# A change to a kernel

A Trainium2 kernel in Tile for eight cores. Each change is traced through the code before it is run; then its result is given, and at the end why.

## The inputs

From the reference program:

~~~python
D_MODEL = 2048
BATCH = 1
SEQ = 512
DEPTH = 1
GRID_W = 64
NA_HEADS = 16
NA_HEAD_DIM = 64
NA_WIDTH = NA_HEADS * NA_HEAD_DIM
NA_WIN_ROWS = 8
NA_WIN_COLS = 16
NA_QBLOCK_COLS = 16
NA_KBLOCK_COLS = NA_QBLOCK_COLS + NA_WIN_COLS
ML_HEADS = 4
ML_HEAD_DIM = 256
ML_WIDTH = ML_HEADS * ML_HEAD_DIM
ML_CHUNK = 128
CONV_WIDTH = 3
D_FF = 5504
LN_EPS = 1e-5
NEG_BIG = -1e30
DEEPNORM_ALPHA = (2 * DEPTH) ** 0.25
DEEPNORM_BETA = (8 * DEPTH) ** -0.25
IN_SIZES = (3 * NA_WIDTH, ML_WIDTH, ML_WIDTH, ML_WIDTH, ML_WIDTH, 4 * ML_HEADS, 2 * D_MODEL)
IN_WIDTH = sum(IN_SIZES)
IN_SPLIT_POINTS = tuple(int(v) for v in np.cumsum(IN_SIZES)[:-1])
kernel_name = "hybrid_natten_mlstm_convglu_deepnorm"
_drawn_inputs = setup_float32
def setup_float32(seed: int = 0) -> dict:
    key = jax.random.key(0)
    ks = jax.random.split(key, 20)
    f32 = jnp.float32
    nrm = lambda k, shape, sc: jax.random.normal(k, shape, f32) * sc
    L = DEPTH
    return {
        "x": nrm(ks[0], (BATCH, SEQ, D_MODEL), 1.0),
        "w_in": nrm(ks[1], (L, D_MODEL, IN_WIDTH), D_MODEL ** -0.5),
        "na_rpb": nrm(ks[2], (L, NA_HEADS, 2 * NA_WIN_ROWS - 1, 2 * NA_WIN_COLS - 1), 0.1),
        "ml_conv_w": nrm(ks[3], (L, CONV_WIDTH, 2 * ML_WIDTH), CONV_WIDTH ** -0.5),
        "ml_conv_b": nrm(ks[4], (L, 2 * ML_WIDTH), 0.02),
        "ml_igate_b": nrm(ks[5], (L, 2 * ML_HEADS), 0.1),
        "ml_fgate_b": jnp.linspace(3.0, 6.0, 2 * ML_HEADS, dtype=f32)[None, :] + nrm(ks[6], (L, 2 * ML_HEADS), 0.1),
        "ml_norm_w": 1.0 + nrm(ks[7], (L, ML_WIDTH), 0.1),
        "w_branch_na": nrm(ks[8], (L, NA_WIDTH, D_MODEL), NA_WIDTH ** -0.5),
        "w_branch_ml": nrm(ks[9], (L, ML_WIDTH, D_MODEL), ML_WIDTH ** -0.5),
        "w_out": nrm(ks[10], (L, D_MODEL, D_MODEL), D_MODEL ** -0.5 * DEEPNORM_BETA),
        "ln1_g": 1.0 + nrm(ks[11], (L, D_MODEL), 0.1),
        "ln1_b": nrm(ks[12], (L, D_MODEL), 0.02),
        "ffn_w_up": nrm(ks[13], (L, D_MODEL, 2 * D_FF), D_MODEL ** -0.5),
        "ffn_conv_w": nrm(ks[14], (L, CONV_WIDTH, D_FF), CONV_WIDTH ** -0.5),
        "ffn_conv_b": nrm(ks[15], (L, D_FF), 0.02),
        "ffn_w_down": nrm(ks[16], (L, D_FF, D_MODEL), D_FF ** -0.5 * DEEPNORM_BETA),
        "ln2_g": 1.0 + nrm(ks[17], (L, D_MODEL), 0.1),
        "ln2_b": nrm(ks[18], (L, D_MODEL), 0.02),
    }
def setup_float32(seed=0):
    import zlib
    import numpy as np
    out = dict(_drawn_inputs(seed))
    spreads = {}
    factors = {'na_rpb': 8.0,
     'ml_conv_b': 8.0,
     'ml_igate_b': 46.005,
     'ml_norm_w': 3.755,
     'ln1_b': 2.775,
     'ffn_conv_b': 8.0,
     'ln2_b': 2.856}
    for name, (base, spread) in spreads.items():
        noise = np.random.default_rng([zlib.crc32(name.encode()), seed]).standard_normal(out[name].shape)
        drawn = base * np.exp(spread * noise) if base else spread * noise
        out[name] = __import__('jax').numpy.asarray(drawn.astype(out[name].dtype))
    for name, factor in factors.items():
        out[name] = (out[name] * factor).astype(out[name].dtype)
    return out
def setup_inputs():
    return {k: jnp.asarray(v).astype(jnp.bfloat16) for k, v in setup_float32(0).items()}
~~~

## The kernel

This version passes the check below.

~~~python
import concourse.bass as bass
from concourse import mybir
from concourse.libnrt import PhysicalAddress
from concourse.kernels.custom_comms.operand import DstId, remote_transfer
from concourse.kernels.custom_comms.subchip_allgather import plan
BF = mybir.dt.bfloat16
F32 = mybir.dt.float32
A = mybir.ActivationFunctionType
OP = mybir.AluOpType
X = mybir.AxisListType.X
ds = bass.ds
GROUPS = [list(range(8))]
ALPHA = 2.0 ** 0.25
EPS = 1e-5
NEG = -1e30
def input_shard_spec():
    C = ("core_a", "core_b", "hbm")
    return {
        "na_rpb": (None, C, None, None),
        "w_branch_na": (None, None, C),
        "w_branch_ml": (None, None, C),
        "w_out": (None, C, None),
        "ffn_conv_w": (None, None, C),
        "ffn_conv_b": (None, C),
        "ffn_w_down": (None, C, None),
    }
def kernel(tc, ins, outs):
    nc = tc.nc
    V, S, G, T, SP = nc.vector, nc.scalar, nc.gpsimd, nc.tensor, nc.sync
    from contextlib import ExitStack
    ctx = ExitStack()
    with ctx:
        ET = mybir.EngineType
        ctx.enter_context(tc.manual_schedule(engines={ET.PE, ET.SP, ET.DVE, ET.Activation}))
        wp = ctx.enter_context(tc.sbuf_pool(name="wp", bufs=1))
        ps = ctx.enter_context(tc.psum_pool(name="ps", bufs=6))
        ptp = ctx.enter_context(tc.psum_pool(name="pt", bufs=2))
        dp = ctx.enter_context(tc.tile_pool(name="dr", bufs=1, space=bass.MemoryType.DRAM))
        def mm_tile(shape, dt=F32):
            return ps.tile(shape, dt, name="mm", tag="mm")
        def tp_tile(shape, dt=F32):
            return ptp.tile(shape, dt, name="tp", tag="tp")
        def after(later, earlier):
            tc.add_manual_dep(later.ins, earlier.ins.name,
                              mybir.DependencyInfo(mybir.DependencyClass.Sync, mybir.DependencyReason.DATA), reason="pace")
        sent = []
        def hold(nm):
            if sent:
                tc.hold_ready_signals(GROUPS, sent[-1], stream=nm)
        pair_plan = plan(2, 0)
        assert pair_plan == plan(2, 1)
        def pair_gather(dst, src, nm):
            with tc.collective(replica_groups=GROUPS, shared_outs=[dst[:]], sems=1, stream=nm) as cc:
                for arm in tc.SwitchCoreId([ET.Pool], n=128):
                    me = pair_plan[arm.pa.phys]
                    cc.remote_dma_fused([
                        remote_transfer(dst_ids=[DstId(rid=to.rid, pnc=to.pnc)], dma_engine_mask=w.engines,
                                        remote_sem=cc.sems[0].sem, src=src, dst=dst[:, me.rank])
                        for w in me.writes for to in [PhysicalAddress.from_phys(w.dst)]])
                cc.wait_inc(cc.sems[0], 16, acquire=[dst[:]])
        wz = wp.tile([128, 512], BF, name="wz")
        V.memset(wz[:].bitcast(F32), 0.0)
        wz2 = wp.tile([1, 2], BF, name="wz2")
        identf = wp.tile([128, 128], F32, name="identf")
        V.memset(identf[:], 0.0)
        G.affine_select(out=identf[:], in_=identf[:], pattern=[[-1, 128]], compare_op=OP.not_equal, fill=1.0, base=0, channel_multiplier=1)
        identb = wp.tile([128, 128], BF, name="identb")
        idc = V.tensor_copy(identb[:], identf[:])
        x_d = ins["x"][0]
        xr = wp.tile([128, 4, 2048], BF, name="xr", tag="bigA")
        xv = x_d.rearrange("(c p) d -> p c d", p=128)
        for a, b in ((0, 256), (256, 512), (512, 1024), (1024, 1536), (1536, 2048)):
            if a == 0:
                x_ld = []
            x_ld.append(S.dma_start(out=xr[:, :, a:b], in_=xv[:, :, a:b]))
            if a == 1024:
                after(x_ld[-1], idc)
        pid = SP.partition_id()
        win = ins["w_in"][0].rearrange("(k p) n -> p k n", p=128)
        w_qk = wp.tile([128, 16, 256], BF, name="w_qk", tag="w8")
        qkcol = 3072 + 256 * (pid // 2) + 1024 * (pid % 2)
        rows = wp.tile([34, 128], BF, name="rows")
        G.memset(rows[:], 0.0)
        chbase = 256 * (pid // 2) + 1024 * (pid % 2)
        for a, b in ((0, 4), (4, 10)):
            SP.dma_start(out=w_qk[:, a:b], in_=win[:, a:b, ds(qkcol, 256)])
        SP.dma_start(out=rows[0:6, :], in_=ins["ml_conv_w"][0].rearrange("i n -> i n")[:, ds(chbase, 256)].rearrange("i (j p) -> i j p", p=128))
        SP.dma_start(out=rows[6:8, :], in_=ins["ml_conv_b"][0:1, ds(chbase, 256)].rearrange("o (j p) -> (o j) p", p=128))
        SP.dma_start(out=w_qk[:, 10:16], in_=win[:, 10:16, ds(qkcol, 256)])
        w_vg = wp.tile([128, 16, 132], BF, name="w_vg", tag="w4")
        flying, gate = [], []
        def load(out, in_):
            ld = SP.dma_start(out=out, in_=in_)
            if gate:
                after(ld, gate.pop())
            if len(flying) >= 3:
                after(ld, flying[-3])
            flying.append(ld)
            return ld
        gate.append(x_ld[3])
        load(w_vg[:, :, 0:128], win[:, :, ds(5120 + pid * 128, 128)])
        w_g16 = wp.tile([128, 16, 16], BF, name="w_g16")
        SP.dma_start(out=w_g16[:], in_=win[:, :, 7168:7184])
        gb16 = wp.tile([1, 16], BF, name="gb16")
        SP.dma_start(out=gb16[:, 0:8], in_=ins["ml_igate_b"][0:1, :])
        SP.dma_start(out=gb16[:, 8:16], in_=ins["ml_fgate_b"][0:1, :])
        w_na = wp.tile([128, 3, 16, 128], BF, name="w_na", tag="w12")
        w_o = wp.tile([128, 16, 256], BF, name="w_o", tag="wo8")
        def load_na(n):
            for i in range(2):
                load(w_na[:, n, 8 * i:8 * i + 8], win[:, 8 * i:8 * i + 8, ds(n * 1024 + pid * 128, 128)])
        load_na(1)
        load_na(0)
        zp = wp.tile([1, 64], BF, name="zp")
        G.memset(zp[:], 0.0)
        rpd = dp.tile([1, 992], BF, name="rpd")
        G.dma_start(out=rpd[:, 0:16], in_=zp[:, 0:16])
        G.dma_start(out=rpd[:, 946:992], in_=zp[:, 0:46])
        G.dma_start(out=rpd[:, 16:946], in_=ins["na_rpb"][0].rearrange("h a b -> (h a b)").rearrange("(o n) -> o n", o=1))
        m16 = wp.tile([16, 3, 32], BF, name="m16")
        G.memset(m16[:], 0.0)
        G.affine_select(out=m16[:, 0], in_=m16[:, 0], pattern=[[1, 32]], compare_op=OP.is_ge, fill=NEG, base=-7, channel_multiplier=1)
        G.affine_select(out=m16[:, 0, 16:32], in_=m16[:, 0, 16:32], pattern=[[-1, 16]], compare_op=OP.is_gt, fill=NEG, base=15 + 8 - 16, channel_multiplier=-1)
        G.affine_select(out=m16[:, 1], in_=m16[:, 1], pattern=[[1, 32]], compare_op=OP.is_ge, fill=NEG, base=-15, channel_multiplier=1)
        G.affine_select(out=m16[:, 1], in_=m16[:, 1], pattern=[[-1, 32]], compare_op=OP.is_gt, fill=NEG, base=15 + 16, channel_multiplier=-1)
        G.affine_select(out=m16[:, 2, 0:16], in_=m16[:, 2, 0:16], pattern=[[1, 16]], compare_op=OP.is_ge, fill=NEG, base=-15 - 8, channel_multiplier=1)
        G.affine_select(out=m16[:, 2], in_=m16[:, 2], pattern=[[-1, 32]], compare_op=OP.is_gt, fill=NEG, base=15 + 24, channel_multiplier=-1)
        Tb = wp.tile([16, 3, 30, 32], BF, name="Tb", tag="t12")
        for pat in range(3):
            src = bass.AP(tensor=rpd[:].tensor, offset=rpd[:].offset + 16 - 8 * pat, ap=[[1, 16], [31, 30], [1, 32]])
            G.dma_start(out=Tb[:, pat], in_=src)
        iflip = wp.tile([128, 128], BF, name="iflip")
        G.memset(iflip[:], 0.0)
        G.affine_select(out=iflip[:], in_=iflip[:], pattern=[[1, 128]], compare_op=OP.not_equal, fill=1.0, base=-127, channel_multiplier=1)
        onesf = wp.tile([128, 128], F32, name="onesf")
        V.memset(onesf[:], 1.0)
        onesb = wp.tile([1, 128], BF, name="onesb")
        V.memset(onesb[:], 1.0)
        tri = wp.tile([128, 2, 128], F32, name="tri")
        G.affine_select(out=tri[:, 0], in_=onesf[:], pattern=[[1, 128]], compare_op=OP.is_ge, fill=0.0, base=0, channel_multiplier=-1)
        G.affine_select(out=tri[:, 1], in_=onesf[:], pattern=[[-1, 128]], compare_op=OP.is_ge, fill=0.0, base=0, channel_multiplier=1)
        bigm = wp.tile([128, 2, 4, 512], BF, name="bigm", tag="br8")
        G.memset(bigm[:].bitcast(F32), 0.0)
        G.affine_select(out=bigm[:, 0], in_=bigm[:, 0], pattern=[[-128, 4], [1, 512]], compare_op=OP.is_ge, fill=1e30, base=0, channel_multiplier=-1)
        G.affine_select(out=bigm[:, 1], in_=bigm[:, 1], pattern=[[128, 4], [-1, 512]], compare_op=OP.is_ge, fill=1e30, base=0, channel_multiplier=1)
        mhalf = wp.tile([128, 4], F32, name="mhalf")
        V.memset(mhalf[:], -0.5)
        vpid = V.partition_id()
        par = vpid % 2
        head = vpid // 2
        xT = wp.tile([128, 16, 512], BF, name="xT", tag="bigB")
        qk_ps = [mm_tile([128, 512]) for _ in range(2)]
        gbrow = wp.tile([1, 132], BF, name="gbrow")
        def gate_cols():
            V.tensor_copy(w_vg[:, :, 128:132].rearrange("p k (a o) -> p k a o", o=1),
                          w_g16[:].rearrange("p k (a h) -> p k a h", h=4)[:, :, :, ds(head, 1)])
            V.memset(gbrow[:], 0.0)
            V.tensor_copy(gbrow[:, 128:132].rearrange("p (a o) -> p a o", o=1),
                          gb16[:].rearrange("p (a h) -> p a h", h=4)[:, :, ds(head, 1)])
        def qk_mm(k):
            for j in range(2):
                T.matmul(qk_ps[j][:], w_qk[:, k, j * 128:(j + 1) * 128], xT[:, k], start=(k == 0), stop=(k == 15))
        wps = mm_tile([128, 512])
        def warm(n):
            for _ in range(n):
                T.matmul(wps[:], wz[:, 0:128], wz[:], start=True, stop=True)
        warm(6)
        ppid = T.partition_id()
        AHEAD = 6
        for k in range(16 + AHEAD):
            if k < 16:
                pt = tp_tile([128, 512], BF)
                for c in range(4):
                    T.transpose(pt[:, c * 128:(c + 1) * 128], xr[:, c, k * 128:(k + 1) * 128], identb[:])
                if k % 2 == 0 or k < 5:
                    V.tensor_copy(xT[:, k], pt[:])
                else:
                    S.copy(xT[:, k], pt[:])
            if k < 2:
                warm(1)
            if AHEAD <= k < 15 + AHEAD:
                qk_mm(k - AHEAD)
        gate_cols()
        for pat in range(3):
            V.tensor_tensor(Tb[:, pat], Tb[:, pat], m16[:, pat:pat + 1].broadcast_to([16, 30, 32]), OP.add)
        Td = dp.tile([16, 6, 480], BF, name="Td")
        SP.dma_start(out=Td[:], in_=Tb[:].rearrange("q a (h d) k -> q (a h) (d k)", h=2))
        load_na(2)
        Ball = wp.tile([128, 6, 256], BF, name="Ball")
        SP.dma_start(out=Ball[:], in_=bass.AP(tensor=Td[:].tensor, offset=Td[:].offset, ap=[[32, 8], [2880, 16], [480, 6], [1, 256]]))
        for i in range(2):
            load(w_o[:, 8 * i:8 * i + 8], win[:, 8 * i:8 * i + 8, ds(6144 + 256 * (pid // 2), 256)])
        for i in range(3):
            SP.dma_start(out=rows[8 + 6 * i:13 + 6 * i, :], in_=ins["ffn_conv_w"][0, i:i + 1, 0:640].rearrange("o (j p) -> (o j) p", p=128))
            SP.dma_start(out=rows[13 + 6 * i:14 + 6 * i, 0:48], in_=ins["ffn_conv_w"][0, i:i + 1, 640:688])
        SP.dma_start(out=rows[26:31, :], in_=ins["ffn_conv_b"][0:1, 0:640].rearrange("o (j p) -> (o j) p", p=128))
        SP.dma_start(out=rows[31:32, 0:48], in_=ins["ffn_conv_b"][0:1, 640:688])
        SP.dma_start(out=rows[32:34, :], in_=ins["ml_norm_w"][0:1, ds(256 * (pid // 2), 256)].rearrange("o (j p) -> (o j) p", p=128))
        cprm_ps = tp_tile([128, 8], BF)
        T.transpose(cprm_ps[:], rows[0:8, :], identb[0:8, 0:8])
        cprm = wp.tile([128, 8], F32, name="cprm")
        V.tensor_copy(cprm[:], cprm_ps[:])
        qk_mm(15)
        mx_ctx = ExitStack()
        mx = mx_ctx.enter_context(tc.sbuf_pool(name="mx", bufs=1))
        qk_s = mx.tile([128, 3, 512], BF, name="qk_s")
        v_s = qk_s[:, 2].rearrange("p (c d) -> p c d", d=128)
        cvs = mx.tile([128, 2, 512], F32, name="cvs", tag="c4", bufs=2)
        for j in range(2):
            S.activation(cvs[:, j], qk_ps[j][:], A.Identity, bias=cprm[:, 6 + j:7 + j], scale=cprm[:, 2 + j:3 + j])
        th_ = mx.tile([128, 2, 512], F32, name="th_", tag="c4", bufs=2)
        for j in range(2):
            V.scalar_tensor_tensor(cvs[:, j, 1:512], qk_ps[j][:, 0:511], cprm[:, 0 + j:1 + j], cvs[:, j, 1:512], OP.mult, OP.add)
            V.scalar_tensor_tensor(cvs[:, j, 0:511], qk_ps[j][:, 1:512], cprm[:, 4 + j:5 + j], cvs[:, j, 0:511], OP.mult, OP.add)
            S.activation(th_[:, j], cvs[:, j], A.Tanh, scale=0.5)
        for j in range(2):
            V.scalar_tensor_tensor(qk_s[:, j], th_[:, j], 1.0, cvs[:, j], OP.add, OP.mult)
        gt = mx.tile([128, 4, 4], F32, name="gt")
        for c in range(4):
            pv = mm_tile([128, 132])
            for k in range(16):
                T.matmul(pv[:], xT[:, k, c * 128:(c + 1) * 128], w_vg[:, k], start=(k == 0), stop=False)
            T.matmul(pv[:], onesb[:], gbrow[:], start=False, stop=True)
            S.copy(v_s[:, c], pv[:, 0:128])
            V.tensor_copy(gt[:, :, c], pv[:, 128:132])
        qkp = mx.tile([128, 2, 1536], BF, name="qkp")
        pair_gather(qkp, qk_s[:].rearrange("p j t -> p (j t)"), "qkv")
        w_mg = wp.tile([128, 2, 16, 256], BF, name="w_mg", tag="w16")
        for n in range(2):
            for i in range(2):
                load(w_mg[:, n, 8 * i:8 * i + 8], win[:, 8 * i:8 * i + 8, ds(7184 + 2048 * n + pid * 256, 256)])
        wup = ins["ffn_w_up"][0].rearrange("(k p) n -> p k n", p=128)
        w_up = wp.tile([128, 16, 2, 640], BF, name="w_up")
        def load_up(n, i):
            for h in (4 * i, 4 * i + 2):
                load(w_up[:, h:h + 2, n], wup[:, h:h + 2, ds(5504 * n + pid * 688, 640)])
        load_up(0, 0)
        load_up(0, 1)
        w_rm = wp.tile([128, 16, 128], BF, name="w_rm", tag="w4")
        V.memset(w_rm[:].bitcast(F32), 0.0)
        w_br = wp.tile([128, 2, 8, 256], BF, name="w_br", tag="br8")
        load(w_br[:, 0], ins["w_branch_na"][0].rearrange("(k p) n -> p k n", p=128))
        load(w_br[:, 1], ins["w_branch_ml"][0].rearrange("(k p) n -> p k n", p=128))
        load_up(0, 2)
        load_up(0, 3)
        xres = wp.tile([128, 4, 256], BF, name="xres")
        xq = x_d.rearrange("(q r) (c f) -> q c r f", q=4, c=8)
        for q in range(4):
            SP.dma_start(out=xres[:, q], in_=xq[q][:, ds(pid * 16, 16), :])
        for n in range(2):
            load(w_rm[:, :, 64 * n:64 * n + 48], wup[:, :, ds(5504 * n + pid * 688 + 640, 48)])
        lnv = wp.tile([128, 4, 256], BF, name="lnv")
        for i, nm in enumerate(("ln1_g", "ln1_b", "ln2_g", "ln2_b")):
            v = ins[nm][0]
            SP.dma_start(out=lnv[:, i], in_=bass.AP(tensor=v.tensor, offset=v.offset, ap=[[256, 8], [0, 16], [1, 256]]))
        w_db = wp.tile([128, 2, 2048], BF, name="w_db", tag="w8")
        wdn = ins["ffn_w_down"][0]
        az = mx.tile([128, 2, 4], F32, name="az")
        V.scalar_tensor_tensor(az[:], gt[:, 2:4], -1.0, gt[:, 2:4], OP.mult, OP.max)
        S.activation(az[:], az[:], A.Exp, scale=-1.0)
        S.activation(az[:], az[:], A.Ln, bias=1.0)
        lf = mx.tile([128, 2, 4], F32, name="lf")
        V.scalar_tensor_tensor(lf[:], gt[:, 2:4], 0.0, az[:], OP.min, OP.subtract)
        cs = mx.tile([128, 2, 4], F32, name="cs")
        V.memset(cs[:], 0.0)
        zer = mx.tile([128, 4], F32, name="zer")
        V.memset(zer[:], 0.0)
        V.tensor_tensor_scan(cs[:, 0, 1:4], lf[:, 0, 0:3], zer[:, 0:3], 0.0, OP.add, OP.add)
        V.tensor_tensor_scan(cs[:, 1, 0:3][:, ::-1], lf[:, 1, 1:4][:, ::-1], zer[:, 0:3], 0.0, OP.add, OP.add)
        kst = [0, 8, 24, 32]
        qn = mx.tile([128, 4, 8, 16], BF, name="qn")
        kn = mx.tile([128, 512], BF, name="kn")
        vn = mx.tile([128, 4, 8, 32], BF, name="vn")
        def na_mm(pn, n, ks):
            for k in ks:
                T.matmul(pn[:], w_na[:, n, k], xT[:, k], start=(k == 0), stop=(k == 15))
        pk = mm_tile([128, 512])
        na_mm(pk, 1, range(16))
        bp = tp_tile([128, 2, 4])
        for d in range(2):
            T.matmul(bp[:, d], tri[:, d], lf[:, d], start=True, stop=False)
            T.matmul(bp[:, d], onesf[:], cs[:, d], start=False, stop=True)
        bc = mx.tile([128, 2, 4], F32, name="bc")
        V.tensor_copy(bc[:], bp[:])
        av = mx.tile([128, 2, 4], F32, name="av")
        V.tensor_tensor(av[:], gt[:, 0:2], bc[:], OP.subtract)
        V.tensor_copy(kn[:], pk[:])
        mb = mx.tile([128, 2, 512], F32, name="mb", tag="c4", bufs=2)
        mbh = mx.tile([128, 2, 256], F32, name="mbh")
        dw = mx.tile([128, 2, 4, 256], F32, name="dw")
        lo = mx.tile([128, 1], F32, name="lo")
        V.memset(lo[:], -3e38)
        pq = mm_tile([128, 512])
        na_mm(pq, 0, range(5))
        for d in range(2):
            pa = mm_tile([128, 512])
            for i in range(4):
                T.matmul(pa[:, i * 128:(i + 1) * 128], av[:, d, i:i + 1].broadcast_to([128, 128]), identf[:], start=True, stop=True)
            if d == 0:
                V.tensor_tensor_scan(mb[:, d], pa[:], lo[:].broadcast_to([128, 512]), -3e38, OP.max, OP.max)
            else:
                V.tensor_tensor_scan(mb[:, d, ::-1], pa[:, ::-1], lo[:].broadcast_to([128, 512]), -3e38, OP.max, OP.max)
        V.tensor_copy(mbh[:], mb[:, :, ds(par * 256, 256)])
        v2 = mx.tile([128, 4, 257], BF, name="v2")
        V.memset(v2[:, :, 256:257], 1.0)
        for r in range(2):
            S.copy(v2[:, :, r * 128:(r + 1) * 128], qkp[:, r, 1024:1536].rearrange("p (c d) -> p c d", d=128))
        for d in range(2):
            mk = mx.tile([128, 4, 256], F32, name="mk", tag="c4", bufs=2)
            V.tensor_tensor(mk[:], mbh[:, d:d + 1].broadcast_to([128, 4, 256]), bigm[:, d, :, ds(par * 256, 256)], OP.add)
            for i in range(4):
                S.activation(dw[:, d, i], mk[:, i], A.Exp, bias=av[:, d, i:i + 1], scale=-1.0)
        na_mm(pq, 0, range(5, 16))
        S.activation(qn[:].rearrange("p j r c -> p r j c"), pq[:].rearrange("p (r j c) -> p r j c", j=4, c=16), A.Copy, scale=0.125)
        pw = mx.tile([128, 2, 4, 256], BF, name="pw", tag="c4", bufs=2)
        sp_ = [mm_tile([128, 2, 256]) for _ in range(2)]
        for i in range(4):
            for j in range(2):
                T.matmul(sp_[i // 2][:, i % 2], qkp[:, 1, j * 512 + i * 128:j * 512 + (i + 1) * 128], qkp[:, 0, ds((ppid % 2) * 256 + j * 512, 256)], start=(j == 0), stop=(j == 1))
        for d in range(2):
            for ii in range(2):
                V.scalar_tensor_tensor(pw[:, d, 2 * ii:2 * ii + 2], sp_[ii][:], 1.0 / 64.0, dw[:, d, 2 * ii:2 * ii + 2], OP.mult, OP.mult)
        mc = tp_tile([128, 2, 2])
        for d in range(2):
            for u in range(2):
                T.matmul(mc[:, d, u:u + 1], mbh[0:1, d, u * 128:(u + 1) * 128], identf[0:1, 0:1], start=True, stop=True)
        emt = mx.tile([128, 2, 2], F32, name="emt")
        V.tensor_tensor(emt[:], mc[:], bc[:, :, ds(par * 2, 2)], OP.add)
        S.activation(emt[:], emt[:], A.Exp, scale=-1.0)
        pv_ = mm_tile([128, 512])
        na_mm(pv_, 2, range(8))
        ysend = wp.tile([128, 2, 512], BF, name="ysend")
        vb = mx.tile([128, 4, 2, 128], BF, name="vb")
        kgrid = kn[:].rearrange("p (r c) -> p r c", c=64)
        sps = {}
        def na_scores(jp):
            for h in range(2):
                sps[jp, h] = mm_tile([128, 2, 256])
            for jj in range(2):
                j = jp * 2 + jj
                for h in range(2):
                    T.matmul(sps[jp, h][:, jj], qn[64 * h:64 * h + 64, j].rearrange("p r c -> p (r c)"),
                             kgrid[64 * h:64 * h + 64, :, kst[j]:kst[j] + 32], start=True, stop=False)
                pat = (0, 1, 1, 2)[j]
                for h in range(2):
                    T.matmul(sps[jp, h][:, jj], iflip[:], Ball[:, pat * 2 + h], start=False, stop=True)
        pes, sms = {}, {}
        def na_exp(jp, h):
            nm = mx.tile([128, 2], F32, name="nm", bufs=2)
            V.tensor_reduce(nm[:], sps[jp, h][:], axis=X, op=OP.max, negate=True)
            sm = sms[jp, h] = mx.tile([128, 2], F32, name="sm", bufs=4)
            pe = pes[jp, h] = mx.tile([128, 2, 256], BF, name="pe", bufs=4)
            for jj in range(2):
                S.activation(pe[:, jj], sps[jp, h][:, jj], A.Exp, bias=nm[:, jj:jj + 1], accum_out=sm[:, jj:jj + 1])
        def na_div(jp, h):
            sm, pe = sms[jp, h], pes[jp, h]
            V.reciprocal(sm[:], sm[:])
            for jj in range(2):
                if h == 0:
                    V.tensor_scalar(pe[:, jj], pe[:, jj], sm[:, jj:jj + 1], None, OP.mult)
                else:
                    S.activation(pe[:, jj], pe[:, jj], A.Copy, scale=sm[:, jj:jj + 1])
        def na_pv(jp, h):
            pt = tp_tile([128, 4, 128], BF)
            for jj in range(2):
                for hf in range(2):
                    T.transpose(pt[:, jj * 2 + hf], pes[jp, h][:, jj, hf * 128:(hf + 1) * 128], identb[:])
            pT = mx.tile([128, 4, 128], BF, name="pT", bufs=2)
            V.tensor_copy(pT[:], pt[:])
            return pT
        def na_out(jp, h, pT):
            for jj in range(2):
                j = jp * 2 + jj
                for hf in range(2):
                    T.matmul(po[64 * h:64 * h + 64, j], vb[:, j, hf, 64 * h:64 * h + 64], pT[:, jj * 2 + hf], start=(hf == 0), stop=(hf == 1))
        hns, mvs = [], []
        def ml_out(u):
            pn = [mm_tile([128, 257]) for _ in range(2)]
            for d in range(2):
                for i in range(4):
                    T.matmul(pn[d][:], pw[:, d, i, u * 128:(u + 1) * 128], v2[:, i], start=(i == 0), stop=(i == 3))
            den = mx.tile([128, 2], F32, name="den", bufs=2)
            for d in range(2):
                V.scalar_tensor_tensor(den[:, d:d + 1], pn[d][:, 256:257], -1.0, emt[:, d, u:u + 1], OP.mult, OP.max)
            for d in range(2):
                V.tensor_tensor(den[:, d:d + 1], pn[d][:, 256:257], den[:, d:d + 1], OP.max)
            V.reciprocal(den[:], den[:])
            h1 = mx.tile([128, 256], F32, name="h1", bufs=2)
            S.activation(h1[:], pn[0][:, 0:256], A.Copy, scale=den[:, 0:1])
            hh = mx.tile([128, 256], F32, name="hh", bufs=2)
            V.scalar_tensor_tensor(hh[:], pn[1][:, 0:256], den[:, 1:2], h1[:], OP.mult, OP.add)
            s6 = mx.tile([128, 6], F32, name="s6", bufs=2)
            V.bn_stats(s6[:], hh[:])
            mv = mx.tile([128, 2], F32, name="mvh", bufs=2)
            V.bn_aggr(mv[:], s6[:])
            V.tensor_scalar(mv[:, 1:2], mv[:, 1:2], EPS, None, OP.add)
            G.tensor_tensor(mv[:, 1:2], mv[:, 1:2], mhalf[:, 0:1], OP.pow)
            mvs.append((hh, mv))
        ml_out(0)
        ml_out(1)
        na_scores(0)
        hh, mv = mvs[0]
        for u in range(2):
            hns.append(mx.tile([128, 256], BF, name="hn", bufs=2))
        V.tensor_scalar(hns[0][:], hh[:], mv[:, 0:1], mv[:, 1:2], OP.subtract, OP.mult)
        na_exp(0, 0)
        hh, mv = mvs[1]
        V.tensor_scalar(hns[1][:], hh[:], mv[:, 0:1], mv[:, 1:2], OP.subtract, OP.mult)
        na_exp(0, 1)
        prm_ps = tp_tile([128, 34], BF)
        T.transpose(prm_ps[:], rows[:], identb[0:34, 0:34])
        prm = wp.tile([128, 34], F32, name="prm")
        V.tensor_copy(prm[:], prm_ps[:])
        nwh = mx.tile([128, 2], F32, name="nwh")
        V.tensor_scalar(nwh[:], prm[:, 32:34], 0.5, None, OP.mult)
        og = mx.tile([128, 2, 256], F32, name="og")
        po_ = mm_tile([128, 2, 256])
        for j in range(2):
            if j == 1:
                na_scores(1)
                na_exp(1, 0)
                na_exp(1, 1)
            for k in range(16):
                T.matmul(po_[:, j], w_o[:, k, j * 128:(j + 1) * 128], xT[:, k, ds((ppid % 2) * 256, 256)], start=(k == 0), stop=(k == 15))
        na_mm(pv_, 2, range(8, 16))
        na_div(0, 0)
        na_div(0, 1)
        pTs = {}
        pTs[0, 0] = na_pv(0, 0)
        S.activation(og[:], po_[:], A.Tanh, scale=0.5)
        for j in range(2):
            V.tensor_scalar(og[:, j], og[:, j], nwh[:, j:j + 1], nwh[:, j:j + 1], OP.mult, OP.add)
        for j in range(4):
            S.copy(vn[:, j], pv_[:].rearrange("p (r c) -> p r c", c=64)[:, :, kst[j]:kst[j] + 32])
        thg = wp.tile([128, 4, 512], F32, name="thg", tag="t12")
        pns = {}
        def merge_gate(hf, n, fs=(0, 1), ks=range(16)):
            if fs[0] == 0 and ks[0] == 0:
                pns[hf, n] = mm_tile([128, 2, 256])
            pn = pns[hf, n]
            for f in fs:
                for k in ks:
                    T.matmul(pn[:, f], w_mg[:, n, k, f * 128:(f + 1) * 128], xT[:, k, hf * 256:(hf + 1) * 256], start=(k == 0), stop=(k == 15))
            if fs[-1] == 1 and ks[-1] == 15:
                S.activation(thg[:, n * 2:n * 2 + 2, hf * 256:(hf + 1) * 256], pn[:], A.Tanh, scale=0.5)
        yall = wp.tile([128, 2, 8, 512], BF, name="yall", tag="bigA")
        def send_y(b, nm):
            hold(nm)
            with tc.collective(replica_groups=GROUPS, shared_outs=[yall[:, b]], sems=1, stream=nm) as cc:
                inc = cc.remote_dma_broadcast_einops(yall[:, b], ysend[:, b], remote_sem=cc.sems[0], repeat="R p f -> S p R f")
                cc.wait_inc(cc.sems[0], inc, acquire=[yall[:, b]])
                sent.append(cc.last_trigger.ins)
                return cc.last_trigger
        pth = tp_tile([128, 2, 256], BF)
        for u in range(2):
            for j in range(2):
                T.transpose(pth[:, j, u * 128:(u + 1) * 128], hns[u][:, j * 128:(j + 1) * 128], identb[:])
        for j in range(2):
            V.tensor_tensor(ysend[:, 1, j * 256:(j + 1) * 256], pth[:, j], og[:, j], OP.mult)
        send_y(1, "ym")
        w_ou = wp.tile([128, 2, 2048], BF, name="w_ou", tag="w12")
        for i in range(2):
            load(w_ou[:, i], ins["w_out"][0, i * 128:(i + 1) * 128, :])
        def vb_t(jp):
            pt = tp_tile([128, 4, 128], BF)
            for jj in range(2):
                for hf in range(2):
                    j = jp * 2 + jj
                    T.transpose(pt[:, jj * 2 + hf], vn[:, j, hf * 4:hf * 4 + 4].rearrange("p r c -> p (r c)"), identb[:])
            S.copy(vb[:, jp * 2:jp * 2 + 2].rearrange("p a b d -> p (a b) d"), pt[:])
        merge_gate(0, 0, (0,), range(8))
        vb_t(0)
        na_div(1, 0)
        na_div(1, 1)
        merge_gate(0, 0, (0,), range(8, 16))
        pTs[0, 1] = na_pv(0, 1)
        vb_t(1)
        merge_gate(0, 0, (1,), range(8))
        po = mm_tile([128, 4, 128])
        na_out(0, 0, pTs[0, 0])
        pTs[1, 0] = na_pv(1, 0)
        na_out(0, 1, pTs[0, 1])
        pTs[1, 1] = na_pv(1, 1)
        merge_gate(0, 0, (1,), range(8, 16))
        na_out(1, 0, pTs[1, 0])
        na_out(1, 1, pTs[1, 1])
        yn = ysend[:, 0].rearrange("p (r j q) -> p j r q", j=4, q=16)
        for j in range(4):
            E = (V.tensor_copy, S.copy)[j % 2]
            E(yn[:, j], po[:, j].rearrange("p (r q) -> p r q", q=16))
        trig = send_y(0, "yn")
        gate.append(trig)
        for i in range(4):
            load_up(1, i)
        merge_gate(0, 1)
        d16 = wp.tile([128, 16], F32, name="d16")
        V.tensor_reduce(d16[:], identf[:].rearrange("p (g t) -> p t g", t=16), axis=X, op=OP.add)
        sel = wp.tile([128, 2, 32], BF, name="sel")
        V.memset(sel[:], 0.0)
        for h in range(2):
            V.tensor_copy(sel[:, h, 16 * h:16 * h + 16], d16[:])
        e8 = wp.tile([128, 128], F32, name="e8")
        V.tensor_scalar(e8[:].rearrange("p (c t) -> p c t", t=16), d16[:].rearrange("p (o t) -> p o t", o=1).broadcast_to([128, 8, 16]), 1.0 / 2048, None, OP.mult)
        mx_ctx.close()
        px = ctx.enter_context(tc.sbuf_pool(name="px", bufs=1, reuse_waits="tile"))
        w_da = px.tile([128, 4, 2048], BF, name="w_da")
        x1 = px.tile([128, 4, 256], F32, name="x1")
        ri2 = wp.tile([128, 2, 2048], BF, name="ri2", tag="wo8")
        ro2 = wp.tile([128, 2, 2048], BF, name="ro2", tag="w16")
        x1T = wp.tile([128, 4, 8, 256], BF, name="x1T", tag="bigB")
        ros = {}
        def reduce_send(q, ri, nm, a=0, b=2048):
            if q not in ros:
                ros[q] = px.tile([128, 2048], BF, name=f"ro{q}")[:] if q < 2 else ro2[:, q - 2]
            ri, ro = ri[:, a:b], ros[q][:, a:b]
            hold(nm)
            with tc.collective(replica_groups=GROUPS, shared_outs=[ro], sems=1, stream=nm) as cc:
                inc = cc.remote_dma_broadcast_einops(ro, ri, remote_sem=cc.sems[0], rearrange="R (S a) d -> S (R a) d")
                cc.wait_inc(cc.sems[0], inc, acquire=[ro])
                rs_trig.append(cc.last_trigger)
                sent.append(cc.last_trigger.ins)
        lns = {}
        def reduce_sum(q, resid):
            ro = ros[q]
            pr = tp_tile([128, 256])
            for h in range(2):
                for i in range(4):
                    T.matmul(pr[32 * i:32 * i + 32], sel[:, h], ro[:, i * 512 + h * 256:i * 512 + h * 256 + 256], start=(h == 0), stop=(h == 1))
            xs = px.tile([128, 256], F32, name="xs", bufs=2)
            sq = px.tile([128, 256], F32, name="sq")
            mv = px.tile([128, 2], F32, name="mv", bufs=2)
            V.scalar_tensor_tensor(xs[:], resid, ALPHA, pr[:], OP.mult, OP.add, accum_out=mv[:, 0:1])
            V.tensor_tensor_reduce(sq[:], xs[:], xs[:], 1.0, 256 * EPS, OP.mult, OP.add, mv[:, 1:2])
            lns[q] = (xs, mv)
        def norm(q, gi, out, behind=None):
            xs, mv = lns[q]
            m2 = tp_tile([128, 2])
            T.matmul(m2[:], e8[:], mv[:], start=True, stop=True)
            nv = px.tile([128, 1], F32, name="nv", bufs=2)
            V.tensor_scalar(nv[:], m2[:, 0:1], m2[:, 0:1], m2[:, 1:2], OP.mult, OP.subtract)
            V.tensor_scalar(nv[:], nv[:], -1.0, EPS, OP.mult, OP.max)
            pw2 = G.tensor_tensor(nv[:], nv[:], mhalf[:, 0:1], OP.pow)
            if behind:
                tc.add_manual_dep(pw2.ins, behind.name, mybir.DependencyInfo(mybir.DependencyClass.NoSync, mybir.DependencyReason.DATA), reason="order on Pool")
            V.scalar_tensor_tensor(xs[:], xs[:], m2[:, 0:1], lnv[:, gi], OP.subtract, OP.mult)
            V.scalar_tensor_tensor(out, xs[:], nv[:], lnv[:, gi + 1], OP.mult, OP.add)
        mixT = px.tile([128, 2, 512], BF, name="mixT")
        pbs = {}
        def ml_branch(q):
            pb = pbs[q] = mm_tile([128, 4, 128])
            for f in range(2):
                for r in range(8):
                    o = (r % 2) * 256 + (q % 2) * 128
                    T.matmul(pb[:, 2 + f], w_br[:, 1, r, f * 128:(f + 1) * 128], yall[:, 1, 2 * (r // 2) + q // 2, o:o + 128], start=(r == 0), stop=(r == 7))
        def na_branch(q):
            tq = slice(q * 128, (q + 1) * 128)
            pb = pbs[q]
            for f in range(2):
                for r in range(8):
                    T.matmul(pb[:, f], w_br[:, 0, r, f * 128:(f + 1) * 128], yall[:, 0, r, q * 128:(q + 1) * 128], start=(r == 0), stop=(r == 7))
            mt = px.tile([128, 4, 128], F32, name="mt", bufs=2)
            V.scalar_tensor_tensor(mt[:], thg[:, :, tq], 1.0, pb[:], OP.add, OP.mult)
            V.tensor_tensor(mixT[:, :, tq], mt[:, 0:2], mt[:, 2:4], OP.add)
        def out_proj(q):
            tq = slice(q * 128, (q + 1) * 128)
            ri = ri2[:, q % 2]
            for d in range(4):
                pw_ = mm_tile([128, 512])
                for f in range(2):
                    T.matmul(pw_[:], mixT[:, f, tq], w_ou[:, f, d * 512:(d + 1) * 512], start=(f == 0), stop=(f == 1))
                if d % 2 == 0:
                    S.mul(ri[:, d * 512:(d + 1) * 512], pw_[:], 0.5)
                else:
                    V.tensor_scalar(ri[:, d * 512:(d + 1) * 512], pw_[:], 0.5, None, OP.mult)
            reduce_send(q, ri, f"rs{q}")
        x1bs = {}
        rs_trig = []
        def ln1(q):
            norm(q, 0, x1[:, q])
            x1b = x1bs[q] = px.tile([128, 256], BF, name="x1b", bufs=2)
            V.tensor_copy(x1b[:], x1[:, q])
        def ln1_send(q):
            x1b = x1bs[q]
            pt = tp_tile([128, 2, 128], BF)
            for u in range(2):
                T.transpose(pt[:, u], x1b[:, u * 128:(u + 1) * 128], identb[:])
            xsd = px.tile([128, 8, 2, 16], BF, name="xsd", bufs=2)
            V.tensor_copy(xsd[:].rearrange("p c u t -> p u c t"), pt[:].rearrange("p u (c t) -> p u c t", t=16))
            hold(f"ag{q}")
            with tc.collective(replica_groups=GROUPS, shared_outs=[x1T[:, q]], sems=1, stream=f"ag{q}") as cc:
                inc = cc.remote_dma_broadcast_einops(x1T[:, q], xsd[:].rearrange("p c u t -> p (c u t)"), remote_sem=cc.sems[0], repeat="R p f -> S p R f")
                cc.wait_inc(cc.sems[0], inc, acquire=[x1T[:, q]])
                sent.append(cc.last_trigger.ins)
        ml_branch(0)
        ml_branch(1)
        na_branch(0)
        na_branch(1)
        merge_gate(1, 0, (0,), range(8))
        out_proj(0)
        out_proj(1)
        merge_gate(1, 0, (0,), range(8, 16))
        merge_gate(1, 0, (1,))
        reduce_sum(0, xres[:, 0])
        merge_gate(1, 1, (0,))
        ln1(0)
        reduce_sum(1, xres[:, 1])
        merge_gate(1, 1, (1,))
        ln1_send(0)
        ml_branch(2)
        ln1(1)
        na_branch(2)
        ml_branch(3)
        ln1_send(1)
        na_branch(3)
        out_proj(2)
        out_proj(3)
        gate.append(rs_trig[-1])
        load(w_db[:, 0], wdn[512:640, :])
        load(w_db[0:48, 1], wdn[640:688, :])
        load(w_db[64:112, 1], wdn[640:688, :])
        for j in range(4):
            load(w_da[:, j], wdn[j * 128:(j + 1) * 128, :])
        gx = wp.tile([128, 6, 514], F32, name="gx", tag="t12")
        V.memset(gx[:, :, 0:1], 0.0)
        V.memset(gx[:, :, 513:514], 0.0)
        hv = wp.tile([128, 2, 6, 512], BF, name="hv", tag="bigA")
        vx, hid = hv[:, 0], hv[:, 1]
        xk = x1T[:].rearrange("p q r (k t) -> p q r k t", t=16)
        def conv(j, w0, w1):
            P = 128 if j < 5 else 48
            n = w1 - w0
            cw = lambda i: prm[0:P, 8 + 6 * i + j:9 + 6 * i + j]
            cv = px.tile([128, 129], F32, name="cvx", bufs=2)
            V.tensor_scalar(cv[0:P, 0:n], gx[0:P, j, w0 + 1:w1 + 1], cw(1), prm[0:P, 26 + j:27 + j], OP.mult, OP.add)
            V.scalar_tensor_tensor(cv[0:P, 0:n], gx[0:P, j, w0:w1], cw(0), cv[0:P, 0:n], OP.mult, OP.add)
            V.scalar_tensor_tensor(cv[0:P, 0:n], gx[0:P, j, w0 + 2:w1 + 2], cw(2), cv[0:P, 0:n], OP.mult, OP.add)
            return cv
        def gelu(j, w0, w1, cv):
            P = 128 if j < 5 else 48
            n = w1 - w0
            ga = px.tile([128, 129], BF, name="ga", bufs=2)
            S.activation(ga[0:P, 0:n], cv[0:P, 0:n], A.Gelu)
            return ga
        def glu(j, w0, w1, ga):
            n = w1 - w0
            if j < 5:
                V.tensor_tensor(hid[:, j, w0:w1], ga[:, 0:n], vx[:, j, w0:w1], OP.mult)
            else:
                for b in (0, 64):
                    V.tensor_tensor(hid[b:b + 48, j, w0:w1], ga[0:48, 0:n], vx[64:112, j, w0:w1], OP.mult)
        def up(q, mid=None):
            t0 = q * 128
            w0, w1 = (0 if q == 0 else t0 - 1), (512 if q == 3 else t0 + 127)
            last = None
            for n, j in enumerate((5, 0, 1, 2, 3, 4)):
                pg = mm_tile([128, 2, 128])
                if j < 5:
                    for g in range(2):
                        for k in range(16):
                            T.matmul(pg[:, g], w_up[:, k, g, j * 128:(j + 1) * 128], xk[:, q, :, k, :], start=(k == 0), stop=(k == 15))
                    S.copy(gx[:, j, 1 + t0:129 + t0], pg[:, 0])
                    S.copy(vx[:, j, t0:128 + t0], pg[:, 1])
                else:
                    for k in range(16):
                        T.matmul(pg[:, 0], w_rm[:, k], xk[:, q, :, k, :], start=(k == 0), stop=(k == 15))
                    S.copy(gx[0:48, j, 1 + t0:129 + t0], pg[0:48, 0])
                    V.tensor_copy(vx[64:112, j, t0:128 + t0], pg[64:112, 0])
                if last:
                    ga = gelu(last[0], w0, w1, last[1])
                cv = conv(j, w0, w1)
                if last:
                    glu(last[0], w0, w1, ga)
                last = (j, cv)
                if mid and n in mid:
                    mid[n]()
            glu(j, w0, w1, gelu(j, w0, w1, cv))
            if mid and 6 in mid:
                mid[6]()
        def down(q, mid=None):
            tq = slice(q * 128, (q + 1) * 128)
            ri = ri2[:, q % 2]
            for dd in range(2):
                pds = [mm_tile([128, 512]) for _ in range(2)]
                for d in range(2):
                    b = 64 * d
                    if q == 3 and dd == 1 and d == 1:
                        T.matmul(pds[d][:, 0:256], hid[b:b + 48, 5, tq], w_db[b:b + 48, 1, 1536:1792], start=True, stop=False)
                        continue
                    T.matmul(pds[d][:], hid[b:b + 48, 5, tq], w_db[b:b + 48, 1, (dd * 2 + d) * 512:(dd * 2 + d + 1) * 512], start=True, stop=False)
                o = dd * 1024
                if q == 3 and dd == 1:
                    ph = mm_tile([128, 256])
                    b = 64
                    T.matmul(ph[:], hid[b:b + 48, 5, tq], w_db[b:b + 48, 1, 1792:2048], start=True, stop=False)
                    n = 0
                    for p, lo_, hi_, E in ((pds[0][:], 1024, 1536, S.copy), (pds[1][:, 0:256], 1536, 1792, S.copy), (ph[:], 1792, 2048, S.copy)):
                        for j in range(5):
                            if mid and (dd, n) in mid:
                                mid[dd, n]()
                            n += 1
                            wj = w_da[:, j] if j < 4 else w_db[:, 0]
                            T.matmul(p, hid[:, j, tq], wj[:, lo_:hi_], start=False, stop=(j == 4))
                        E(ri[:, lo_:hi_], p)
                else:
                    for n, (j, d) in enumerate([(j, d) for j in range(5) for d in range(2)]):
                        if mid and (dd, n) in mid:
                            mid[dd, n]()
                        wj = w_da[:, j] if j < 4 else w_db[:, 0]
                        T.matmul(pds[d][:], hid[:, j, tq], wj[:, (dd * 2 + d) * 512:(dd * 2 + d + 1) * 512], start=False, stop=(j == 4))
                    S.copy(ri[:, o:o + 512], pds[0][:])
                    V.tensor_copy(ri[:, o + 512:o + 1024], pds[1][:])
                if q == 3 and dd == 0:
                    reduce_send(q, ri, f"rs{q}{dd}", o, o + 1024)
            if q < 3:
                reduce_send(q, ri, f"rd{q}")
        oq = outs[0][0].rearrange("(q n) d -> q n d", q=4)
        fins, falls = {}, {}
        def norm2(q):
            fins[q] = px.tile([128, 256], BF, name="fin", bufs=2)
            norm(q, 2, fins[q][:], sent[-1] if q == 3 else None)
        def gather_send(cc, q, a, b, sem):
            f8 = falls[q][:].rearrange("p (c f) -> p c f", c=8)
            return cc.remote_dma_broadcast_einops(f8[:, a:b], fins[q][16 * a:16 * b], remote_sem=sem, repeat="R (c t) f -> S (R t) c f", sizes={"c": b - a})
        def new_fall(q):
            falls[q] = px.tile([128, 2048], BF, name="fall", bufs=2)
        def gather(q, parts=((0, 8),)):
            new_fall(q)
            fall = falls[q]
            f8 = fall[:].rearrange("p (c f) -> p c f", c=8)
            hold(f"fi{q}")
            with tc.collective(replica_groups=GROUPS, shared_outs=[fall[:]], sems=len(parts), stream=f"fi{q}") as cc:
                incs = [gather_send(cc, q, a, b, sem) for (a, b), sem in zip(parts, cc.sems)]
                for (a, b), sem, inc in zip(parts, cc.sems, incs):
                    cc.wait_inc(sem, inc, acquire=[f8[:, a:b]])
                sent.append(cc.last_trigger.ins)
        def store(q):
            fall = falls[q]
            for h in range(2):
                if q == 3:
                    (SP, S)[h].dma_start(out=oq[q][:, 1024 * h:1024 * h + 1024], in_=fall[:, 1024 * h:1024 * h + 1024])
                else:
                    SP.dma_start(out=oq[q, 64 * h:64 * h + 64], in_=fall[64 * h:64 * h + 64])
        def finish_q(q):
            norm2(q)
            gather(q)
            store(q)
        up(0, {1: lambda: reduce_sum(2, xres[:, 2]), 2: lambda: reduce_sum(3, xres[:, 3]), 3: lambda: ln1(2), 4: lambda: ln1(3)})
        up(1, {0: lambda: ln1_send(2), 2: lambda: ln1_send(3)})
        down(0)
        up(2, {2: lambda: reduce_sum(0, x1[:, 0]), 6: lambda: finish_q(0)})
        down(1)
        up(3, {2: lambda: reduce_sum(1, x1[:, 1]), 6: lambda: finish_q(1)})
        down(2)
        down(3, {(1, 2): lambda: reduce_sum(2, x1[:, 2]), (1, 8): lambda: norm2(2)})
        new_fall(2)
        ri, ro, fall = ri2[:, 1, 1024:2048], ros[3][:, 1024:2048], falls[2]
        hold("rs31")
        with tc.collective(replica_groups=GROUPS, shared_outs=[ro, fall[:]], sems=2, stream="rs31") as cc:
            i0 = cc.remote_dma_broadcast_einops(ro, ri, remote_sem=cc.sems[0], rearrange="R (S a) d -> S (R a) d")
            i1 = gather_send(cc, 2, 0, 8, cc.sems[1])
            cc.wait_inc(cc.sems[0], i0, acquire=[ro])
            cc.wait_inc(cc.sems[1], i1, acquire=[fall[:]])
            sent.append(cc.last_trigger.ins)
        store(2)
        reduce_sum(3, x1[:, 3])
        norm2(3)
        gather(3, ((0, 4), (4, 8)))
        store(3)
~~~

## The check

Each version is built for the chip and then run in the instruction-level simulator with its race detector on. The run must end, and the outputs must be finite and agree with the reference within bounds. A version can fail by a data race, a semaphore race, a deadlock, NaN or inf, wrong values, a read of memory that it has not written, or a refusal by the build. The simulator fills memory that was never written with NaN and refuses most reads of bytes that still belong to an earlier tile. Tile gives a tile its slot at its first write; tiles of one tag take their slots in the order in which the code first writes them, while other ready work may be reordered; a deadlock over slots is found when the kernel is built.

## Change 1, to the kernel above

~~~diff
--- before.py
+++ after.py
@@ -509,23 +509,34 @@
         ro2 = wp.tile([128, 2, 2048], BF, name="ro2", tag="w16")
         x1T = wp.tile([128, 4, 8, 256], BF, name="x1T", tag="bigB")
         ros = {}
+        def reduce_add(q, ri, nm):
+            ros[q] = px.tile([128, 256], BF, name="rc", bufs=2)[:]
+            hold(nm)
+            with tc.collective(replica_groups=GROUPS, shared_outs=[ros[q]], shared_ins=[ri], sems=1, stream=nm) as cc:
+                inc = cc.remote_dma_broadcast_einops(ros[q], ri.rearrange("p (c f) -> p c f", c=8), remote_sem=cc.sems[0], reduce="R (S t) c f -> S (c t) f", op=OP.add)
+                cc.wait_inc(cc.sems[0], inc, acquire=[ros[q]])
+                sent.append(cc.last_trigger.ins)
+                rs_trig.append(cc.last_trigger)
         def reduce_send(q, ri, nm, a=0, b=2048):
-            if q not in ros:
-                ros[q] = px.tile([128, 2048], BF, name=f"ro{q}")[:] if q < 2 else ro2[:, q - 2]
+            if a == 0:
+                ros[q] = ro2[:, q % 2]
             ri, ro = ri[:, a:b], ros[q][:, a:b]
             hold(nm)
             with tc.collective(replica_groups=GROUPS, shared_outs=[ro], sems=1, stream=nm) as cc:
                 inc = cc.remote_dma_broadcast_einops(ro, ri, remote_sem=cc.sems[0], rearrange="R (S a) d -> S (R a) d")
                 cc.wait_inc(cc.sems[0], inc, acquire=[ro])
+                sent.append(cc.last_trigger.ins)
                 rs_trig.append(cc.last_trigger)
-                sent.append(cc.last_trigger.ins)
         lns = {}
         def reduce_sum(q, resid):
             ro = ros[q]
-            pr = tp_tile([128, 256])
-            for h in range(2):
-                for i in range(4):
-                    T.matmul(pr[32 * i:32 * i + 32], sel[:, h], ro[:, i * 512 + h * 256:i * 512 + h * 256 + 256], start=(h == 0), stop=(h == 1))
+            if ro.shape[1] == 256:
+                pr = ro
+            else:
+                pr = tp_tile([128, 256])
+                for h in range(2):
+                    for i in range(4):
+                        T.matmul(pr[32 * i:32 * i + 32], sel[:, h], ro[:, i * 512 + h * 256:i * 512 + h * 256 + 256], start=(h == 0), stop=(h == 1))
             xs = px.tile([128, 256], F32, name="xs", bufs=2)
             sq = px.tile([128, 256], F32, name="sq")
             mv = px.tile([128, 2], F32, name="mv", bufs=2)
@@ -572,7 +583,7 @@
                     S.mul(ri[:, d * 512:(d + 1) * 512], pw_[:], 0.5)
                 else:
                     V.tensor_scalar(ri[:, d * 512:(d + 1) * 512], pw_[:], 0.5, None, OP.mult)
-            reduce_send(q, ri, f"rs{q}")
+            (reduce_add if q in (2, 3) else reduce_send)(q, ri, f"rs{q}")
         x1bs = {}
         rs_trig = []
         def ln1(q):
@@ -712,7 +723,7 @@
                 if q == 3 and dd == 0:
                     reduce_send(q, ri, f"rs{q}{dd}", o, o + 1024)
             if q < 3:
-                reduce_send(q, ri, f"rd{q}")
+                (reduce_add if q in (0, 1) else reduce_send)(q, ri, f"rd{q}")
         oq = outs[0][0].rearrange("(q n) d -> q n d", q=4)
         fins, falls = {}, {}
         def norm2(q):
~~~

### Trace

1. The diff, hunk by hunk.
 - Hunk 1a adds `reduce_add`: a `px` tile `rc`, [128, 256] BF, two slots; a collective with `shared_ins=[ri]`, one semaphore and `reduce=..., op=OP.add`.
 - Hunk 1b alters `reduce_send`: the `ro0`/`ro1` tiles of `px` go, and every q now lands in `ro2[:, q % 2]`, bound when `a == 0`.
 - Hunk 1c swaps the `sent` and `rs_trig` appends.
 - Hunk 1d lets `reduce_sum` take `pr = ro` when the width is 256, skipping the `sel` matmuls and a "tp" bank.
 - Hunk 2: `out_proj` uses `reduce_add` for q 2 and 3.
 - Hunk 3: `down` uses `reduce_add` for q 0 and 1.

2. Layout of `reduce_add`. `ri.rearrange("p (c f) -> p c f", c=8)` is [128, 8, 256]. In "R (S t) c f -> S (c t) f", 128 rows give S=8 and t=16, and the result has 8·16 = 128 rows of 256. Row 16c+t holds column block c of token t. The old path wrote `pr[32 * i:32 * i + 32]` from columns i*512 + h*256, so block c = 2i+h sat at rows 16c to 16c+15. `xres` is loaded as "(q r) (c f) -> q c r f", the same row order. Shapes and meaning agree. How the builder carries out the add over R (who clears the target, in what precision) is not in the lines shown.

3. `pr = ro` in `reduce_sum`. The readers are `V.scalar_tensor_tensor(xs[:], resid, ALPHA, pr[:], ...)`. Both inputs are now SBUF, [128, 256], starting at partition 0; the first is bf16 or fp32. No quadrant differs, and VectorE may read bf16 from SBUF. `ro` is an AP, since `[:]` was applied, and `pr[:]` slices it again. Legal.

4. Slots of `rc`. The allocations in code order are q=2 and q=3 from `out_proj`, then q=0 and q=1 from `down`. The third takes the slot of the first. Its last reader is `reduce_sum(2, xres[:, 2])`, a callback in `up(0)`, coded before `down(0)`. The fourth follows `reduce_sum(3, xres[:, 3])`, also in `up(0)`. No cycle there.

5. Bindings of `ros`. `down(2)` calls `reduce_send` with a=0, so `ros[2] = ro2[:, 0]`. `down(3)` at dd=0 calls with a=0, b=1024, so `ros[3] = ro2[:, 1]`, and the tail reads `ros[3][:, 1024:2048]` of the same buffer. The stale `rc` binding for 3 is replaced in time. `reduce_sum(3, x1[:, 3])` then sees width 2048 and takes the matmul path.

6. Space and appends. `px` loses two tiles of 4096 bytes per partition and gains 2·512. Space shrinks. Both appends still run inside the same block, so `hold` and `gate.append(rs_trig[-1])` see the same last trigger.

7. First write of `ro2`. Declared as `wp.tile([128, 2, 2048], BF, name="ro2", tag="w16")`, in a pool with `bufs=1`. The other tile of that tag is `w_mg = wp.tile([128, 2, 16, 256], BF, name="w_mg", tag="w16")`, 16384 bytes against 8192. One slot serves both. Before the change, q 0 and 1 received in `px`, and the first write of `ro2` came from `out_proj(2)`. Now it comes from `out_proj(0)`, through `reduce_send(0)` with `ros[0] = ro2[:, 0]`. Question: are all reads of `w_mg` coded by then?

8. Reads of `w_mg` are in `merge_gate`: `T.matmul(pn[:, f], w_mg[:, n, k, ...], xT[...])`. The code order is `merge_gate(1, 0, (0,), range(8))`, `out_proj(0)`, `out_proj(1)`, `merge_gate(1, 0, (0,), range(8, 16))`, `merge_gate(1, 0, (1,))`, `reduce_sum(0, xres[:, 0])`, `merge_gate(1, 1, (0,))`, `ln1(0)`, `reduce_sum(1, ...)`, `merge_gate(1, 1, (1,))`. So after `out_proj(0)` there remain 8 + 16 matmuls of n=0 and 32 of n=1 that read `w_mg`. The two tiles overlap in their use, with one slot.

9. Can the slot pass over before those reads? A tile's release depends on all its accessors, so `w_mg` is released only after the last matmul of `merge_gate(1, 1, (1,))`. `ro2` takes its slot at its first write, in the collective "rs0", and that waits for the release. The 24 n=0 matmuls could still run on PE, as they depend only on `w_mg`, `xT` and a "mm" bank.

10. Next on PE is `reduce_sum(0)`: `T.matmul(pr[32 * i:32 * i + 32], sel[:, h], ro[:, i * 512 + h * 256:...])` with `ro = ro2[:, 0]`. Its width is 2048, so the new short path is not taken. It needs the data of "rs0" through `cc.wait_inc(cc.sems[0], inc, acquire=[ro])`. Could `merge_gate(1, 1, ...)` be moved ahead of it? `tc.manual_schedule(engines={ET.PE, ET.SP, ET.DVE, ET.Activation})` names PE, so its code order is kept.

11. The circle: `reduce_sum(0)` on PE needs `ro2`; `ro2` needs the slot of `w_mg`; that slot needs `merge_gate(1, 1, (0,))` and `(1,)`; these stand behind `reduce_sum(0)` on PE. No peer's action can break it. It is a slot cycle inside the schedule, seen when the kernel is built, before any data moves.

12. Could it instead be an overwrite of live weights? That would need the slot to be handed over with reads pending, which the release rule excludes. The second half, `ro2[:, 1]` for q=1, belongs to the same tile and adds nothing new.

13. Remaining places: reuse of `ri2[:, 0]` by `down(0)` after peers use it as `shared_ins` depends on left-out lines, and lies later in any case. Weighing: the layout, bindings, `rc` slots and operands close, while the w16 slot cycle holds on every schedule allowed by the fixed PE order. The forecast is a deadlock over slots found by the build.

Verdict before the run: it deadlocks (chance of passing: 3 in 100).

### Result

The version deadlocked.

~~~text
concourse.bass_interp.DeadlockException: Deadlock detected!
Tile ro2_1103 (needed by I-1205, InstRemoteDMABroadcastHostgenTriggerAnt from kernel.py::525) is waiting for a slot of tag 'w16' of pool 'wp' (bufs=1); all of that tag's slots are held by w_mg_601.
If the tiles on a line above must be live at the same time, raise bufs= for their tag or give some of them another tag.
Core 0, ins I-1207, InstRemoteDMABroadcastHostgenTriggerAnt from kernel.py::526 deadlocked waiting for instruction I-1205, InstRemoteDMABroadcastHostgenTriggerAnt from kernel.py::525 to complete in instruction I-1207
Core 0, ins I-1208, InstRemoteWaitInc from kernel.py::527 deadlocked waiting for instruction I-1207, InstRemoteDMABroadcastHostgenTriggerAnt from kernel.py::526 to complete in instruction I-1208
Core 0, ins I-1208, InstRemoteWaitInc from kernel.py::527 deadlocked waiting for instruction I-1205, InstRemoteDMABroadcastHostgenTriggerAnt from kernel.py::525 to start in instruction I-1208
Core 0, ins I-1226, InstNoOp from kernel.py::49 deadlocked waiting for instruction I-1207, InstRemoteDMABroadcastHostgenTriggerAnt from kernel.py::526 to start in instruction I-1226
Core 0, ins I-1227, InstRemoteDMABroadcastHostgenTriggerAnt from kernel.py::525 deadlocked waiting for instruction I-1226, InstNoOp from kernel.py::49 to start in instruction I-1227
Core 0, ins I-1229, InstRemoteDMABroadcastHostgenTriggerAnt from kernel.py::526 deadlocked waiting for instruction I-1227, InstRemoteDMABroadcastHostgenTriggerAnt from kernel.py::525 to complete in instruction I-1229
Core 0, ins I-1230, InstRemoteWaitInc from kernel.py::527 deadlocked waiting for instruction I-1229, InstRemoteDMABroadcastHostgenTriggerAnt from kernel.py::526 to complete in instruction I-1230
Core 0, ins I-1230, InstRemoteWaitInc from kernel.py::527 deadlocked waiting for instruction I-1227, InstRemoteDMABroadcastHostgenTriggerAnt from kernel.py::525 to start in instruction I-1230
[cut]
~~~

## Trying a fix

Steps 8 to 11 found it: I-1205 is the "rs0" send at line 525, which needs ro2_1103 in 'w16', still held by w_mg_601 for `merge_gate(1, 1, ...)`. ro2 needs storage free at `out_proj(0)`; px lost exactly 8192 bytes, and the later rc can use w16.

~~~diff
--- before.py
+++ after.py
@@ -507,9 +507,10 @@
         x1 = px.tile([128, 4, 256], F32, name="x1")
         ri2 = wp.tile([128, 2, 2048], BF, name="ri2", tag="wo8")
-        ro2 = wp.tile([128, 2, 2048], BF, name="ro2", tag="w16")
+        ro2 = px.tile([128, 2, 2048], BF, name="ro2")
+        rc2 = wp.tile([128, 2, 256], BF, name="rc2", tag="w16")
         x1T = wp.tile([128, 4, 8, 256], BF, name="x1T", tag="bigB")
         ros = {}
         def reduce_add(q, ri, nm):
-            ros[q] = px.tile([128, 256], BF, name="rc", bufs=2)[:]
+            ros[q] = rc2[:, q % 2]
             hold(nm)
             with tc.collective(replica_groups=GROUPS, shared_outs=[ros[q]], shared_ins=[ri], sems=1, stream=nm) as cc:
~~~

ro2 no longer waits for w_mg. rc2 is first written by `reduce_add(2)`, coded after the last `merge_gate`. px holds 8192 bytes for ro2, as ro0 and ro1 did, so space does not grow. The hidden risk is rewriting ri2 while peers pull it; `reduce_sum` waits for their 64 reads and precedes the matching `down` through hid. Builder rules for shared_ins and bf16 rounding remain, so passing is likely but not certain. Chance of passing: 73 in 100.

The patched version passed the check.

The run confirms that the build orders the patched version and that its outputs pass; it was not run on a chip. The patch cures the fault and keeps the `reduce_add` collectives, but it gives back all of the `px` space that the change had saved: 8192 - 1024 = 7168 bytes per partition. Moving `rc` into 'w16' was not tested alone. "I-1205 is the "rs0" send at line 525" is false: line 525 opens the collective, and the send is line 526. Coding `merge_gate(1, 1, ...)` before `reduce_sum(0, ...)` would also open the circle by this reading, but it was not run.

## Why change 1 failed

A tile gets its slot at its first write, as the check states, and an earlier holder gives the slot up only after its last access, so with a one-slot tag no instruction that needs the new tile's data may stand before that access on an engine whose order is kept. Before the change q 0 and 1 received in `px` tiles, and the first receive into `ro2` came from `out_proj(2)`, coded after every `merge_gate`. After it the first receive comes from `out_proj(0)`, and `merge_gate(1, 1, ...)`, which still reads `w_mg`, stands on PE behind `reduce_sum(0, ...)`, which needs that receive. The leg through PE is read from the code, as the printed part of the message lists no matmul.

On a chip. The build stops while the instructions are being ordered, so no program exists and nothing reaches a chip.

The trace in hindsight. The forecast was right: step 7 found the shared tag and the earlier first write, and step 11 closed the circle through the fixed order of PE. Steps 4 and 8 hold on recount. Step 2 left the clearing and precision of the add open, and the pass of the patched version, which keeps the `reduce_add` collective, speaks for them in the simulator only. Step 13 left the reuse of `ri2[:, 0]` to left-out lines, but the printed lines order it, given that a broadcast with `reduce=` is a read and its semaphore counts the peers' reads of this core's source: `acquire=[ros[q]]` makes `reduce_sum(2, xres[:, 2])` wait for the peers' 64 reads, and the matmuls of `down(0)` read `hid` that VectorE writes after it.

To carry over. When a change moves a receive into a tile that shares a one-slot tag, find the tile's new first write and check that every read of the slot's earlier holder can finish without the data that write delivers.
